# A change to a kernel

A Trainium2 kernel in raw Bass. Each change is traced through the code before it is run; then its result is given, and at the end why.

## The inputs

From the reference program:

~~~python
D_MODEL = 1024
BATCH = 1
SEQ = 256
DEPTH = 2
N_META = 16
N_A = DEPTH // 2
N_B = DEPTH - N_A
N_HEADS = 8
HEAD_DIM = D_MODEL // N_HEADS
D_FF = 2816
CONV_WIDTH = 3
BLOCK = 128
PAD = (-N_META) % BLOCK
LN_EPS = 1e-5
DEEPNORM_ALPHA = (2 * DEPTH) ** 0.25
DEEPNORM_BETA = (8 * DEPTH) ** -0.25
NEG_INF = -1e30
DEPTH_2 = 1
PAD_2 = BLOCK - N_META
EPS = 1e-6
NEG = -1e30
SSD_INNER = 2 * D_MODEL
SSD_HEADDIM = 64
SSD_HEADS = SSD_INNER // SSD_HEADDIM
SSD_GROUPS = 4
SSD_HPG = SSD_HEADS // SSD_GROUPS
SSD_STATE = 128
SSD_CONV = 4
SSD_XBC = SSD_INNER + 2 * SSD_GROUPS * SSD_STATE
ATT_HEADS = 16
ATT_KV_HEADS = 2
ATT_HEADDIM = 64
ATT_GQ = ATT_HEADS // ATT_KV_HEADS
WINDOW = 128
ATT_Q = ATT_HEADS * ATT_HEADDIM
ATT_KV = ATT_KV_HEADS * ATT_HEADDIM
REL_BUCKETS = 32
REL_MAX_DIST = 128
FFN_CONV = 3
N_BRANCH = 2
IN_WIDTHS = (SSD_INNER, SSD_XBC, SSD_HEADS, ATT_Q, ATT_KV, ATT_KV, D_MODEL, D_MODEL)
_drawn_inputs = setup_inputs
def setup_inputs(seed=0):
    out = dict(first_inputs(seed))
    for name, value in second_inputs(seed + 1).items():
        if name != "x":
            out[name + "_2"] = value
    return out
def setup_inputs(seed=0):
    import zlib
    import numpy as np
    out = dict(_drawn_inputs(seed))
    spreads = {}
    factors = {'ssd_conv_b_2': 7.92, 'attn_sinks_2': 8.0, 'gate_b_2': 2.719, 'ffn_conv_b_2': 8.0}
    for name, (base, spread) in spreads.items():
        noise = np.random.default_rng([zlib.crc32(name.encode()), seed]).standard_normal(out[name].shape)
        drawn = base * np.exp(spread * noise) if base else spread * noise
        out[name] = __import__('jax').numpy.asarray(drawn.astype(out[name].dtype))
    for name, factor in factors.items():
        out[name] = (out[name] * factor).astype(out[name].dtype)
    return out
~~~

## The kernel

This version passes the check below. Parts that the changes do not touch are left out, as marked.

~~~python
import math
from contextlib import ExitStack
import numpy as np
import concourse.bass as bass
from concourse import mybir
from concourse.alu_op_type import AluOpType as ALU
F32 = mybir.dt.float32
F32R = mybir.dt.float32r
ACT = mybir.ActivationFunctionType
AX = mybir.AxisListType
T = 272
NMETA = 16
D = 1024
KD = 8
FF = 2816
KF = 22
ALPHA = 4 ** 0.25
QT = ((0, 16), (16, 144), (144, 272))
ST = ((0, 128), (128, 256), (256, 272))
TS = 14
NV = T - TS
NEG = -1e30
STRIP = 384
MSTRIP = 288
# ... lines 25 to 31 left out
    def bucket(dist):
        d = np.maximum(dist, 0)
        big = 16 + (np.log(np.maximum(d, 16).astype(np.float32) / np.float32(16))
                    / np.float32(math.log(128 / 16)) * np.float32(16)).astype(np.int32)
        return np.where(d < 16, d, np.minimum(big, 31))
# ... lines 37 to 43 left out
PENDING = "freed by a side step that is still to come"
class Queue:
    def __init__(self, sem):
        self.items, self.sem, self.n = [], sem, 0
    def wait(self, *tickets):
        for t in tickets:
            if t is None:
                continue
            if isinstance(t, list):
                self.wait(*t)
            else:
                self.items.append(("wait", t[0], t[1]))
    def quiet(self, fn, *after):
        self.wait(*after)
        self.items.append(("run", fn, None, 0))
    def do(self, fn, *after):
        self.wait(*after)
        self.n += 1
        self.items.append(("run", fn, self.sem, 1))
        return (self.sem, self.n)
    def dma(self, fn, sem, *after):
        self.wait(*after)
        self.items.append(("run", fn, sem, 16))
    def place(self):
        inner = Queue(None)
        self.items.append(("place", inner))
        return inner
# ... lines 71 to 83 left out
def program(nc, A, out, scratch):
    ctx = ExitStack()
    with ctx:
        build(nc, A, out, scratch, ctx)
def build(nc, A, out, scratch, ctx):
    uid = [0]
    def sb(stack, shape, dt=F32):
        uid[0] += 1
        return stack.enter_context(nc.sbuf_tensor(f"t{uid[0]}", shape, dt))
    def sem(name):
        return ctx.enter_context(nc.semaphore(name))
    PE, AC, DV, GP, SP = (Queue(sem(f"s_{n}")) for n in ("pe", "act", "dve", "pool", "sp"))
    NR, NH, LA = 4, 3, 2
# ... lines 97 to 99 left out
    H = sb(ctx, [128, KD, T])
    XH = sb(ctx, [128, KD, T], F32R)
    XL = sb(ctx, [128, KD, T], F32R)
    PV = sb(ctx, [128, 4, 128])
# ... lines 104 to 109 left out
    RS = sb(ctx, [128, T])
    LNV = sb(ctx, [128, T])
    cc = sb(ctx, [128, 4])
    PS = [ctx.enter_context(nc.psum_tensor(f"ps{i}", [128, 512], F32)) for i in range(8)]
# ... lines 114 to 116 left out
    WF, FB, RB = sb(b1, [128, KD, 8]), sb(b1, [8, 1]), sb(b1, [32, 16])
    cstk = ExitStack()
    XC = sb(b1, [128, KD, T])
# ... lines 120 to 126 left out
    s_raw = [sem(f"s_raw{i}") for i in range(NR)]
    GP.wait((s_raw[0], 16))
    GP.dma(lambda e: e.dma_start(cm[:], A["c_cm"]), s_c)
    GP.dma(lambda e: e.dma_start(tri[:], A["c_tri"]), s_c)
    rows = [
        [("ln_gain", "l a (c p) -> (l a c) p"), ("ln_bias", "l a (c p) -> (l a c) p"),
# ... lines 133 to 141 left out
    for t, parts in enumerate(rows):
        for name, how in parts:
# ... lines 144 to 148 left out
            r0, n = nrow[t], v.shape[0]
            GP.dma(lambda e, t=t, r0=r0, n=n, v=v: e.dma_start(prow[r0:r0 + n, t, :], v), s_p)
            col[key] = (t, r0)
            nrow[t] += n
            n_p += 16
    def pc(key, i):
        t, r0 = col[key]
        return PV[:, t, r0 + i:r0 + i + 1]
    s_f, s_b = sem("s_f"), sem("s_b")
    GP.dma(lambda e: e.dma_start(WF[:], A["kv_w"][:, 2048:2056].rearrange("(k p) c -> p k c", p=128)), s_f)
    GP.dma(lambda e: e.dma_start(FB[:], A["f_bias"].rearrange("(p a) -> p a", a=1)), s_f)
    GP.dma(lambda e: e.dma_start(RB[:], A["rel_bias_2"]), s_f)
    m_c = DV.do(lambda e: e.memset(mean1[:], 1.0 / 1024))
    DV.do(lambda e: e.memset(mean5[:], 1.0 / 512))
# ... lines 163 to 201 left out
    def run_side(n):
        while n > 0 and side:
            side.pop(0)()
            n -= 1
    pair, ring, credit = [0], [(0, 2)], [0.0]
    cur = [0]
    def gemm(src, nk, c0, nch, xs, n0, n1, evac):
        pair[0] = (pair[0] + 1) % len(ring[0])
        b0 = cur[0] = ring[0][pair[0]]
        N = n1 - n0
# ... lines 212 to 214 left out
        for kg in range(0, nk, 8):
            g = min(8, nk - kg)
            n, hi, lo, ready = unit(src[kg * 128:(kg + g) * 128, c0:c0 + 128 * nch], g, 128 * nch)
            spots = [(AC.place(), DV.place())]
            if kg == 0:
# ... lines 220 to 250 left out
    def advance(share):
        if not side:
            credit[0] = 0.0
            return
        credit[0] += rate[0] * share / 24
        while credit[0] >= 1:
            credit[0] -= 1
            run_side(1)
    def drain():
        run_side(len(side) + 1000)
    def split(src, hi, lo, *after):
        a = AC.do(lambda e: e.activation(hi, src, ACT.Copy), *after)
        d = DV.do(lambda e: e.tensor_tensor(lo, src, hi.bitcast(F32), ALU.subtract), a, *after)
        return [a, d]
    def ptr(o, i, rows):
        return lambda e: e.transpose(o, i, ident[0:rows, 0:rows])
    def copy_act(o, i, scale=1.0):
        return lambda e: e.activation(o, i, ACT.Copy, scale=scale)
    def fn_act(o, i, f, **kw):
        return lambda e: e.activation(o, i, f, **kw)
    def tt(o, a, b, op):
        return lambda e: e.tensor_tensor(o, a, b, op)
    def stt(o, a, s, b, op0, op1):
        return lambda e: e.scalar_tensor_tensor(out=o, in0=a, scalar=s, in1=b, op0=op0, op1=op1)
    def ts(o, a, s1, s2, op0, op1=None):
        if op1 is None:
            return lambda e: e.tensor_scalar(o, a, s1, None, op0)
        return lambda e: e.tensor_scalar(o, a, s1, s2, op0, op1)
    def mm(o, a, b, st=True, sp=True):
        return lambda e: e.matmul(o, a, b, start=st, stop=sp)
    def now():
        return [(q.sem, q.n) for q in (PE, AC, DV, GP) if q.n]
    xs = []
    h_t = [None] * KD
# ... lines 285 to 296 left out
    def params(t):
        n = nrow[t]
        k = PE.do(ptr(PS[6][:, 0:n], prow[0:n, t, :], n), (s_p, n_p), bank[6])
        bank[6] = AC.do(copy_act(PV[:, t, 0:n], PS[6][:, 0:n]), k)
        p_t.append(bank[6])
        prow_done.append(k)
    for t in range(4):
        side.append(lambda t=t: params(t))
    fence = now()
    cstk.close()
    R = sb(b1, [128, KD, T])
    SQ = sb(b1, [128, 4, T])
    KXH = sb(b1, [128, KD, T], F32R)
    KXL = sb(b1, [128, KD, T], F32R)
    r_free = [list(fence) + [prow_done]]
    acc_t, last_t = [None], [None]
    def residual(j, n0):
        def evac(ps, tk):
            free = []
            for m in range(2):
                k = 2 * j + m
                t = DV.do(stt(R[:, k, n0:T], H[:, k, n0:T], ALPHA, ps[m], ALU.mult, ALU.add),
                          tk[m], h_t[k], r_free[0])
                free.append(t)
# ... lines 321 to 330 left out
    def rstd(psum, tk, eps, n):
        a = AC.do(fn_act(LNV[:, 0:n], psum, ACT.Ln, bias=cc[:, eps:eps + 1]), tk, m_c)
        return a, AC.do(fn_act(RS[:, 0:n], LNV[:, 0:n], ACT.Exp, scale=-0.5), a)
    def layer_norm(i, hi, lo, n0=0, spread=False):
        drain()
        res, d, a1, c_t, t = [], [None] * KD, [None] * KD, [None] * 4, {}
        mean, var = PS[7][:, n0:T], PS[6][:, n0:T]
        def means():
            AC.do(fn_act(cc[:, 3:4], cc[:, 2:3], ACT.Ln), m_c)
            PE.quiet(mm(mean, mean1[:], LNV[:, n0:T], True, False), acc_t[0], bank[7])
            PE.quiet(mm(mean, mean1[:], R[:, 6, n0:T], False, False), last_t[0][0])
            t["mean"] = PE.do(mm(mean, mean1[:], R[:, 7, n0:T], False, True), last_t[0][1])
        def centre(j):
            s = slice(2 * j, 2 * j + 2)
            m = mean.unsqueeze(1).to_broadcast([128, 2, T - n0])
            c_t[j] = DV.do(tt(XC[:, s, n0:T], R[:, s, n0:T], m, ALU.subtract), t["mean"], r_free[0])
            q = slice(2 * (j % 2), 2 * (j % 2) + 2)
            t["sq", j] = AC.do(fn_act(SQ[:, q, n0:T], XC[:, s, n0:T], ACT.Square), c_t[j], t.get(("var", j - 2)))
            bank[7] = c_t[j]
        def variance(j):
            for k in (2 * j, 2 * j + 1):
                f = mm(var, mean1[:], SQ[:, k % 4, n0:T], k == 0, k == KD - 1)
                t["var", j] = PE.do(f, t["sq", j], bank[6] if k == 0 else None)
        def root():
            bank[6], t["r"] = rstd(var, t["var", 3], 0, T - n0)
        def scale(k):
            d[k] = DV.do(tt(XC[:, k, n0:T], XC[:, k, n0:T], RS[:, 0:T - n0], ALU.mult), t["r"], c_t[k // 2])
        def high(k):
            g, b = pc("ln_gain", 8 * i + k), pc("ln_bias", 8 * i + k)
            a1[k] = AC.do(fn_act(hi[:, k, n0:T], XC[:, k, n0:T], ACT.Identity, scale=g, bias=b), d[k], p_t)
        def whole(k):
            g, b = pc("ln_gain", 8 * i + k), pc("ln_bias", 8 * i + k)
            h_t[k] = AC.do(fn_act(H[:, k, n0:T], XC[:, k, n0:T], ACT.Identity, scale=g, bias=b), d[k])
            if hi is not None:
                l = DV.do(tt(lo[:, k, n0:T], H[:, k, n0:T], hi[:, k, n0:T].bitcast(F32), ALU.subtract), h_t[k])
                res.append((hi[:, k, :], lo[:, k, :], a1[k], l))
            if k == KD - 1:
                r_free[0] = [c_t[-1], t["var", 3], h_t[k], l if hi is not None else None]
# ... lines 369 to 377 left out
            drain()
        return res
    def ffn(wg, wu, wd, xs, n0=0):
        with ExitStack() as st:
            fence = now()
            HH, HL = sb(st, [128, KF, T], F32R), sb(st, [128, KF, T], F32R)
            SG = [sb(st, [128, 2, T]) for _ in range(2)]
            hid = []
            sg_t, hp_free = [None, None], [fence, fence]
            ring[0] = (0, 2, 4)
            for j in range(11):
                s = j % 2
                def evac_g(ps, tk):
                    sg_t[s] = [AC.do(fn_act(SG[s][:, m, n0:T], ps[m], ACT.Silu), tk[m], hp_free[s]) for m in range(2)]
                    return sg_t[s]
                def evac_u(ps, tk):
                    free = [DV.do(stt(SG[s][:, m, n0:T], SG[s][:, m, n0:T], 0.5, ps[m], ALU.mult, ALU.mult),
                                  tk[m], sg_t[s][m]) for m in range(2)]
                    hs = [split(SG[s][:, m, n0:T], HH[:, 2 * j + m, n0:T], HL[:, 2 * j + m, n0:T], free[m], fence)
                          for m in range(2)]
                    hp_free[s] = hs[0] + hs[1]
                    hid.extend((HH[:, 2 * j + m, :], HL[:, 2 * j + m, :], *hs[m]) for m in range(2))
                    return free
                gemm(wg, KD, 256 * j, 2, xs, n0, T, evac_g)
                gemm(wu, KD, 256 * j, 2, xs, n0, T, evac_u)
            drain()
            for j in range(4):
                gemm(wd, KF, 256 * j, 2, hid, n0, T, residual(j, n0))
            ring[0] = (0, 2)
    def short_conv(xs):
        with ExitStack() as st:
            fence = now()
            CH, CL = sb(st, [128, KD, T], F32R), sb(st, [128, KD, T], F32R)
            CT = [sb(st, [128, 2, T]) for _ in range(2)]
            Y = [sb(st, [128, 2, T]) for _ in range(2)]
            w_in = A["conv_w_in"][0]
            res = []
            u_free, y_free = [fence, fence], [fence, fence]
            ct, yt = [None], [None]
            for j in range(4):
                s = j % 2
                def evac_c(ps, tk):
                    ct[0] = [AC.do(copy_act(CT[s][:, m, :], ps[m]), tk[m], u_free[s]) for m in range(2)]
                    return ct[0]
                def evac_v(ps, tk):
                    u = [DV.do(tt(CT[s][:, m, :], CT[s][:, m, :], ps[m], ALU.mult), tk[m], ct[0][m]) for m in range(2)]
                    y = [DV.do(ts(Y[s][:, m, :], CT[s][:, m, :], pc("conv_w", 16 + 2 * j + m), None, ALU.mult),
                               u[m], p_t, y_free[s]) for m in range(2)]
                    for o in (1, 2):
                        y = [DV.do(stt(Y[s][:, m, o:T], CT[s][:, m, 0:T - o], pc("conv_w", 8 * (2 - o) + 2 * j + m),
                                       Y[s][:, m, o:T], ALU.mult, ALU.add), y[m]) for m in range(2)]
                    u_free[s] = y
                    yt[0] = y
                    return u
                def evac_b(ps, tk):
                    free = [DV.do(tt(Y[s][:, m, :], Y[s][:, m, :], ps[m], ALU.mult), tk[m], yt[0][m]) for m in range(2)]
                    hs = [split(Y[s][:, m, :], CH[:, 2 * j + m, :], CL[:, 2 * j + m, :], free[m], fence)
                          for m in range(2)]
                    y_free[s] = hs[0] + hs[1]
                    res.extend((CH[:, 2 * j + m, :], CL[:, 2 * j + m, :], *hs[m]) for m in range(2))
                    return free
                gemm(w_in, KD, 1024 + 256 * j, 2, xs, 0, T, evac_c)
                gemm(w_in, KD, 2048 + 256 * j, 2, xs, 0, T, evac_v)
                gemm(w_in, KD, 256 * j, 2, xs, 0, T, evac_b)
            for j in range(4):
                gemm(A["conv_w_out"][0], KD, 256 * j, 2, res, 0, T, residual(j, 0))
    ffn(A["ffn1_wg"][0], A["ffn1_wu"][0], A["ffn1_wd"][0], xs)
    xs = layer_norm(0, XH, XL)
    short_conv(xs)
    xs = layer_norm(1, XH, XL)
    ffn(A["ffn2_wg"][0], A["ffn2_wu"][0], A["ffn2_wd"][0], xs)
    kxs = layer_norm(2, KXH, KXL)
    fg = ExitStack()
    NCF = sb(fg, [128, T])
    NCH, NCL = sb(fg, [128, T], F32R), sb(fg, [128, T], F32R)
    CTT = sb(fg, [128, 3, 8])
    xf = XC[:, :, :].rearrange("p a c -> p (a c)")
    rf = R[:, :, :].rearrange("p a c -> p (a c)")
    CB = [xf[:, 0:528], xf[:, 528:1056]]
    Z8, L8 = xf[0:8, 1056:1328], xf[0:8, 1328:1600]
    XM, SMK = rf[0:16, 0:1024], rf[0:16, 1024:1024 + STRIP + MSTRIP]
    HOT = SQ[0:32, :, :].rearrange("p a c -> p (a c)")[:, 0:STRIP + MSTRIP]
    s_nc = []
    v = {}
    fence = now()
    GP.dma(lambda e: e.dma_start(XM, A["meta_tokens_2"]), s_b, fence)
    GP.dma(lambda e: e.dma_start(HOT, A["c_hot"]), s_b)
    GP.dma(lambda e: e.dma_start(SMK, A["c_smask"]), s_b)
    v["zero"] = [DV.do(lambda e, b=b: e.memset(b, 0.0), fence) for b in CB]
    def logits(k):
        v["t"] = PE.do(mm(PS[6][0:8, 0:T], WF[:, k, :], H[:, k, :], k == 0, k == KD - 1),
                       (s_f, 48), h_t[k], bank[6] if k == 0 else None)
    def logits_out():
        v["z"] = v["t"] = AC.do(fn_act(Z8, PS[6][0:8, 0:T], ACT.Identity, bias=FB[:, 0:1]), v["t"])
        bank[6] = v["z"]
    def softplus_steps(z, n, tmp, v):
        def s1():
            v["t"] = AC.do(fn_act(tmp, z, ACT.Abs), v["t"])
        def s2():
            v["t"] = AC.do(fn_act(tmp, tmp, ACT.Exp, scale=-1.0), v["t"])
        def s3():
            v["t"] = AC.do(fn_act(tmp, tmp, ACT.Ln, bias=cc[0:n, 2:3]), v["t"], m_c)
        return [s1, s2, s3]
    def log_gate():
        v["t"] = DV.do(stt(CB[0][0:8, 256:256 + T], Z8, 0.0, L8, ALU.min, ALU.subtract), v["t"], v["zero"])
    def cumsum_steps(bufs, n, v):
        def add(i, s):
            a, b = bufs[i], bufs[1 - i]
            v["t"] = DV.do(tt(b[0:n, 256:256 + T], a[0:n, 256:256 + T], a[0:n, 256 - s:256 - s + T], ALU.add), v["t"])
        return [lambda i=i: add(i % 2, 1 << i) for i in range(9)]
    C = CB[1][:, 256:256 + T]
    def gates_out():
        v["a"] = AC.do(fn_act(NCF[:], C, ACT.Copy, scale=-1.0), v["t"])
    def gates_split():
        s_nc.extend(split(NCF[:], NCH[:], NCL[:], v["a"]))
    def gates_T():
        for i, (q0, q1) in list(enumerate(QT))[1:]:
            k = PE.do(ptr(PS[6][0:q1 - q0, 8 * i:8 * i + 8], C[0:8, q0:q1], 8), v["t"], bank[6])
        bank[6] = AC.do(copy_act(CTT[:, 1:3, :], PS[6][:, 8:24].rearrange("p (a c) -> p a c", a=2)), k)
        s_nc.append(bank[6])
    def meta2():
        for k in range(KD):
            t = PE.do(ptr(PS[6][:, 16 * k:16 * k + 16], XM[:, k * 128:(k + 1) * 128], 16), (s_b, 48), bank[6])
        t = DV.do(lambda e: e.tensor_copy(H[:, :, 0:16], PS[6][:, 0:128].rearrange("p (k t) -> p k t", k=KD)),
                  t, v["z"])
        bank[6] = t
        h_t[:] = [[x, t] for x in h_t]
        r_free[0] = r_free[0] + [t] + s_nc
    WS = STRIP + MSTRIP
    sv = scratch
    def strips():
        k = PE.do(mm(PS[6][0:16, 0:STRIP], RB[:], HOT[:, 0:STRIP]), (s_b, 48), (s_f, 48), bank[6])
        k2 = PE.do(mm(PS[7][0:16, 0:MSTRIP], RB[:], HOT[:, STRIP:]), bank[7])
        d = DV.do(tt(SMK[:, 0:STRIP], SMK[:, 0:STRIP], PS[6][0:16, 0:STRIP], ALU.add), k)
        d2 = DV.do(tt(SMK[:, STRIP:], SMK[:, STRIP:], PS[7][0:16, 0:MSTRIP], ALU.add), k2)
        bank[6], bank[7] = d, d2
        GP.dma(lambda e: e.dma_start(sv.rearrange("q h j -> h q j"),
                                     SMK.unsqueeze(1).to_broadcast([16, 128, WS])), s_b, d, d2)
        r_free[0] = r_free[0] + [(s_b, 64)]
    side += [lambda k=k: logits(k) for k in range(KD)] + [logits_out]
    side += softplus_steps(Z8, 8, L8, v) + [log_gate] + cumsum_steps(CB, 8, v)
    side += [gates_out, gates_split, gates_T, meta2, strips]
    ffn(A["ffn1_wg"][1], A["ffn1_wu"][1], A["ffn1_wd"][1], kxs, NMETA)
    xs = layer_norm(3, XH, XL, NMETA, spread=True)
    def zero_pad(bufs, fence):
        return [DV.do(lambda e, b=b: e.memset(b[:], 0.0), fence) for b in bufs]
    class Softmax:
        def __init__(self, st, fence, tiles):
            self.tiles = tiles
            self.SS = [sb(st, [128, 432]) for _ in range(2)]
            self.P = [sb(st, [128, 432]) for _ in range(3)]
            self.PT0 = [sb(st, [128, T]) for _ in range(1)]
            self.PT1 = [sb(st, [128, 256]) for _ in range(1)]
            self.PT2 = [sb(st, [128, 128]) for _ in range(1)]
            self.MX = [sb(st, [128, 3]) for _ in range(2)]
            self.NM = [sb(st, [128, 3]) for _ in range(2)]
            self.SM = [sb(st, [128, 3]) for _ in range(2)]
            self.RC = [sb(st, [128, 3]) for _ in range(2)]
            self.init = zero_pad(self.MX + self.SM + self.PT0, fence)
            self.fence = fence
            self.p_free, self.s_free, self.pt_free = [None] * 3, [None] * 2, None
            self.p_t, self.ex_t = [None] * 3, [None] * 2
        COLS = ((416, 432), (272, 416), (0, 272))
        def reduce_exp(self, h, s_t, sink=None):
            i, P = h % 2, self.P[h % 3]
            SS, MX, NM, SM = (x[i] for x in (self.SS, self.MX, self.NM, self.SM))
            mx = []
            for q in self.tiles:
                c0, c1 = self.COLS[q]
                n = 16 if q == 0 else 128
                mx.append(DV.do(lambda e, c0=c0, c1=c1, n=n, q=q: e.tensor_reduce(
                    MX[0:n, q:q + 1], SS[0:n, c0:c1], AX.X, ALU.max), s_t[q], self.init))
            if sink is None:
                nm = DV.do(ts(NM[:], MX[:], -1.0, None, ALU.mult), mx)
            else:
                nm = DV.do(ts(NM[:], MX[:], sink, -1.0, ALU.max, ALU.mult), mx)
            ex = []
            for q in self.tiles:
                c0, c1 = self.COLS[q]
                n = 16 if q == 0 else 128
                ex.append(AC.do(fn_act(P[0:n, c0:c1], SS[0:n, c0:c1], ACT.Exp, bias=NM[0:n, q:q + 1],
                                       accum_out=SM[0:n, q:q + 1]), nm, self.p_free[h % 3], self.fence))
            self.s_free[i] = ex
            es = None
            if sink is not None:
                es = AC.do(fn_act(MX[:], NM[:], ACT.Exp, bias=sink), nm)
            self.ex_t[i] = ex, es
        def normalise(self, h):
            i, P = h % 2, self.P[h % 3]
            MX, SM, RC = (x[i] for x in (self.MX, self.SM, self.RC))
            ex, es = self.ex_t[i]
            if es is not None:
                ex = [DV.do(tt(SM[:], SM[:], MX[:], ALU.add), es, ex)]
            rc = [DV.do(lambda e: e.reciprocal(RC[:, 1:3], SM[:, 1:3]), ex)]
            if 0 in self.tiles:
                rc.append(DV.do(lambda e: e.reciprocal(RC[0:16, 0:1], SM[0:16, 0:1])))
            pt = []
            for q in self.tiles:
                c0, c1 = self.COLS[q]
                n = 16 if q == 0 else 128
                pt.append(DV.do(ts(P[0:n, c0:c1], P[0:n, c0:c1], RC[0:n, q:q + 1], None, ALU.mult), rc))
            self.p_t[h % 3] = pt
        def transposes(self, h):
            P = self.P[h % 3]
            PE.wait(self.p_t[h % 3], bank[6])
            t0 = 16
            if 0 in self.tiles:
                t0 = 0
                PE.quiet(ptr(PS[6][0:16, 0:16], P[0:16, 416:432], 16))
            PE.quiet(ptr(PS[6][0:16, 16:144], P[:, 272:288], 128))
            PE.quiet(ptr(PS[6][0:16, 144:272], P[:, 0:16], 128))
            k6 = PE.do(ptr(PS[6][:, 272:400], P[:, 144:272], 128))
            a0 = AC.do(copy_act(self.PT0[0][0:16, t0:272], PS[6][0:16, t0:272]), k6, self.pt_free, self.init)
            a2 = AC.do(copy_act(self.PT2[0][:], PS[6][:, 272:400]), k6)
            bank[6] = a2
            return [a0, a2]
        def transposes2(self, h):
            P = self.P[h % 3]
            PE.quiet(ptr(PS[7][:, 0:128], P[:, 288:416], 128), bank[7])
            k7 = PE.do(ptr(PS[7][:, 128:256], P[:, 16:144], 128))
            self.p_free[h % 3] = k7
            a1 = DV.do(lambda e: e.tensor_copy(self.PT1[0][:], PS[7][:, 0:256]), k7, self.pt_free, self.fence)
            bank[7] = a1
            return [a1]
    def pipeline(h, a, n, b, b2, re, c, heads=8):
        r = []
        for step, x in ((a, h), (n, h - 1), (c, h - 3), (re, h), (b, h - 2), (b2, h - 2)):
            if 0 <= x < heads:
                r.append(lambda step=step, x=x: step(x))
        return r
    with ExitStack() as st:
        fence = now()
        OH, OL = sb(st, [128, KD, T], F32R), sb(st, [128, KD, T], F32R)
        QF, KF_, VF = ([sb(st, [128, 2, T]) for _ in range(2)] for _ in range(3))
        VM = [sb(st, [128, 3, 128]) for _ in range(4)]
        sm = Softmax(st, fence, (2, 1))
        vm_init = zero_pad(VM, fence)
        heads = {}
        ores = [None] * 8
        qkv_free = [fence, fence]
        def step_a(h):
            p, m, i = (h // 2) % 2, h % 2, h % 2
            q, k, v = QF[p][:, m, :], KF_[p][:, m, :], VF[p][:, m, :]
            inq = heads[h // 2]
            e_r = identR[:, h:h + 1].to_broadcast([128, 128])
            PE.wait(inq, bank[4], s_nc, t_idr)
            PE.quiet(mm(PS[4][:, 0:T], q[:, 144:272], k, True, False))
            PE.quiet(mm(PS[4][:, 0:T], e_r, NCH[:, :], False, False))
            k4 = PE.do(mm(PS[4][:, 0:T], e_r, NCL[:, :], False, True))
            PE.wait(bank[5])
            PE.quiet(mm(PS[5][:, 0:144], q[:, 16:144], k[:, 0:144], True, False))
            PE.quiet(mm(PS[5][:, 0:144], e_r, NCH[:, 0:144], False, False))
            k5 = PE.do(mm(PS[5][:, 0:144], e_r, NCL[:, 0:144], False, True))
            s2 = DV.do(stt(sm.SS[i][:, 0:272], PS[4][:, 0:T], CTT[:, 2, h:h + 1], cm[:], ALU.add, ALU.add),
                       k4, sm.s_free[i], fence, (s_c, 32))
            s1 = DV.do(stt(sm.SS[i][:, 272:416], PS[5][:, 0:144], CTT[:, 1, h:h + 1], cm[:, 128:272],
                           ALU.add, ALU.add), k5)
            bank[4], bank[5] = s2, s1
            PE.wait(bank[6])
            for t, (k0, k1) in enumerate(QT):
                kv = PE.do(ptr(PS[6][0:k1 - k0, 128 * t:128 * t + 128], v[:, k0:k1], 128))
            vf = heads.get(("vm", h - 4))
            a = AC.do(copy_act(VM[h % 4][0:16, 0, :], PS[6][0:16, 0:128]), kv, vf, vm_init)
            b = AC.do(copy_act(VM[h % 4][:, 1:3, :], PS[6][:, 128:384].rearrange("p (t c) -> p t c", t=2)), kv, vf)
            bank[6] = b
            heads[("v", h)] = [a, b]
            if m == 1:
                qkv_free[p] = [kv]
            heads[("s", h)] = [None, s1, s2]
        def step_re(h):
            sm.reduce_exp(h, heads[("s", h)])
        def step_b(h):
            heads[("pt", h)] = sm.transposes(h)
        def step_b2(h):
            heads[("pt", h)] += sm.transposes2(h)
        def step_c(h):
            i = h % 2
            PE.wait(heads[("pt", h)], heads[("v", h)], bank[7])
            PE.quiet(mm(PS[7][:, 16:T], VM[h % 4][:, 0, :], sm.PT0[0][:, 16:T], True, False))
            PE.quiet(mm(PS[7][:, 16:T], VM[h % 4][:, 1, :], sm.PT1[0][:], False, False))
            t = PE.do(mm(PS[7][:, 144:T], VM[h % 4][:, 2, :], sm.PT2[0][:], False, True))
            sm.pt_free = t
            heads[("vm", h)] = t
            s = split(PS[7][:, 16:T], OH[:, h, 16:T], OL[:, h, 16:T], t, fence)
            bank[7] = s
            ores[h] = (OH[:, h, :], OL[:, h, :], *s)
        def take(dst, p, scale, key, n0):
            def evac(ps, tk):
                t = [AC.do(copy_act(dst[p][:, m, n0:T], ps[m], scale), tk[m], qkv_free[p]) for m in range(2)]
                heads[key] = heads.get(key, []) + t
                return t
            return evac
        def kv(j):
            gemm(A["kv_w"], KD, 256 * j, 2, kxs, 0, T, take(KF_, j % 2, 1.0, j, 0))
            gemm(A["kv_w"], KD, 1024 + 256 * j, 2, kxs, 0, T, take(VF, j % 2, 1.0, j, 0))
        rate[0] = 24
        kv(0)
        drain()
        rate[0] = 6
        for j in range(4):
            p = j % 2
            if j:
                kv(j)
            gemm(A["attn_w_q"][0], KD, 256 * j, 2, xs, NMETA, T, take(QF, p, 1.0 / math.sqrt(128), j, NMETA))
            if j:
                drain()
            side.extend(x for h in (2 * j, 2 * j + 1) for x in pipeline(h, step_a, sm.normalise, step_b, step_b2, step_re, step_c))
        side.extend(pipeline(8, step_a, sm.normalise, step_b, step_b2, step_re, step_c))
        side.extend(pipeline(9, step_a, sm.normalise, step_b, step_b2, step_re, step_c))
        side.extend(pipeline(10, step_a, sm.normalise, step_b, step_b2, step_re, step_c))
        drain()
        rate[0] = 2
        for j in range(4):
            gemm(A["attn_w_o"][0], KD, 256 * j, 2, ores, NMETA, T, residual(j, NMETA))
    xs = layer_norm(4, XH, XL, NMETA)
    fg.close()
    ffn(A["ffn2_wg"][1], A["ffn2_wu"][1], A["ffn2_wd"][1], xs, NMETA)
    layer_norm(5, None, None, NMETA)
    fence = now()
    b1.close()
    b2 = ExitStack()
    u_stk = ExitStack()
    SQ2 = sb(u_stk, [128, 4, T])
    UT = sb(u_stk, [128, KD, T])
    def rms_norm(key, n0, fence, emit):
        n = T - n0
        var_t, free = None, [fence, fence]
        for j in range(4):
            q = slice(2 * (j % 2), 2 * (j % 2) + 2)
            a = AC.do(fn_act(SQ2[:, q, 0:n], H[:, 2 * j:2 * j + 2, n0:T], ACT.Square),
                      h_t[2 * j], h_t[2 * j + 1], free[j % 2])
            for k in (2 * j, 2 * j + 1):
                f = mm(PS[6][:, 0:n], mean1[:], SQ2[:, k % 4, 0:n], k == 0, k == KD - 1)
                var_t = PE.do(f, a, bank[6] if k == 0 else None)
            free[j % 2] = var_t
        a, r = rstd(PS[6][:, 0:n], var_t, 1, n)
        bank[6] = a
        d = []
        for k in range(KD):
            d.append(DV.do(tt(UT[:, k, 0:n], H[:, k, n0:T], RS[:, 0:n], ALU.mult), r, h_t[k], fence))
        emit([UT[:, k, 0:n] for k in range(KD)], d, [pc(key, k) for k in range(KD)])
    def normed(key, n0, fence):
        res = []
        def emit(u, d, w):
            hi = [XH[:, k, n0:T] for k in range(KD)]
            a = [AC.do(fn_act(hi[k], u[k], ACT.Copy, scale=w[k]), d[k], p_t) for k in range(KD)]
            for k in range(KD):
                l = DV.do(stt(XL[:, k, n0:T], u[k], w[k], hi[k].bitcast(F32), ALU.mult, ALU.subtract), a[k])
                res.append((XH[:, k, :], XL[:, k, :], a[k], l))
        rms_norm(key, n0, fence, emit)
        return res
    us = normed("norm_mix_w_2", 0, fence)
    W_IN = A["w_in_2"][0]
    u_stk.close()
    Z0, X_0, DT0, Q0, K0, GS0, GA0 = 0, 2048, 5120, 5152, 6176, 6432, 7456
    ma = ExitStack()
    GA = sb(ma, [128, KD, NV])
    ZS = sb(ma, [128, 16, NV])
    fence0 = now()
    with ExitStack() as st:
        fence = now()
        AH, AL = sb(st, [128, KD, NV], F32R), sb(st, [128, KD, NV], F32R)
        SNK = sb(st, [128, 16])
        B2 = sb(st, [128, 16, 272])
        B1 = sb(st, [128, 16, 16])
        B0 = sb(st, [16, 16, 16])
        QR = [sb(st, [128, T]) for _ in range(8)]
        KZ = [[sb(st, [128, T]) for _ in range(2)] for _ in range(2)]
        VV = sb(st, [128, T])
        VM = sb(st, [128, 3, 128])
        sm = Softmax(st, fence, (2, 1, 0))
        sk = A["attn_sinks_2"]
        GP.dma(lambda e: e.dma_start(SNK[:], bass.AP(tensor=sk.tensor, offset=sk.offset, ap=[[0, 128], [1, 16]])),
               s_b, fence)
        PT_ = 16 * WS
        def shifted(off, nq, n):
            return bass.AP(tensor=sv.tensor, offset=sv.offset + off, ap=[[PT_ - 1, nq], [WS, 16], [1, n]])
        GP.dma(lambda e: e.dma_start(B2[:, :, 16:272], shifted(127, 128, 256)), s_b, (s_b, 64))
        GP.dma(lambda e: e.dma_start(B2[:, :, 0:16], shifted(STRIP + 271 - 144, 128, 16)), s_b)
        GP.dma(lambda e: e.dma_start(B1[:], shifted(STRIP + 271 - 16, 128, 16)), s_b)
        GP.dma(lambda e: e.dma_start(B0[:], shifted(STRIP + 271, 16, 16)), s_b)
        bias_in = (s_b, 64 + 80)
        kz_init = zero_pad([KZ[0][0], KZ[0][1], KZ[1][0], KZ[1][1], VM], fence)
        q_t = [None] * 8
        kv_t = []
        ares = [None] * 8
        def evac_q(j):
            def evac(ps, tk):
                t = [AC.do(copy_act(QR[2 * j + m][:], ps[m], 0.125), tk[m], fence) for m in range(2)]
                q_t[2 * j], q_t[2 * j + 1] = t
                return t
            return evac
        def evac_kv(ps, tk):
            for g in range(2):
                for par in range(2):
                    o = KZ[par][g][64 * par:64 * par + 64, :]
                    kv_t.append(AC.do(copy_act(o, ps[0][64 * g:64 * g + 64, :]), tk[0], kz_init))
            v = DV.do(lambda e: e.tensor_copy(VV[:], ps[1]), tk[1], fence)
            def vt():
                PE.wait(v, bank[6])
                for t, (k0, k1) in enumerate(QT):
                    k = PE.do(ptr(PS[6][0:k1 - k0, 128 * t:128 * t + 128], VV[:, k0:k1], 128))
                a = AC.do(copy_act(VM[0:16, 0, :], PS[6][0:16, 0:128]), k, kz_init)
                b = AC.do(copy_act(VM[:, 1:3, :], PS[6][:, 128:384].rearrange("p (t c) -> p t c", t=2)), k)
                bank[6] = b
                kv_t.extend([a, b])
            side.append(vt)
            return [kv_t[3], v]
        pts = {}
        def swa_a(h):
            c, par, g, i = h // 2, h % 2, h // 8, h % 2
            q, kz = QR[c], KZ[par][g]
            PE.wait(q_t[c], kv_t, bank[4])
            k4 = PE.do(mm(PS[4][:, 0:T], q[:, 144:272], kz[:]))
            PE.wait(bank[5])
            PE.quiet(mm(PS[5][:, 0:144], q[:, 16:144], kz[:, 0:144]))
            k5 = PE.do(mm(PS[5][0:16, 144:160], q[:, 0:16], kz[:, 0:16]))
            SS = sm.SS[i]
            s2 = DV.do(tt(SS[:, 0:272], PS[4][:, 0:T], B2[:, h, :], ALU.add), k4, bias_in, sm.s_free[i], fence)
            DV.do(tt(SS[:, 272:288], PS[5][:, 0:16], B1[:, h, :], ALU.add), k5)
            s1 = DV.do(tt(SS[:, 288:416], PS[5][:, 16:144], B2[:, h, 144:272], ALU.add))
            s0 = DV.do(tt(SS[0:16, 416:432], PS[5][0:16, 144:160], B0[:, h, :], ALU.add))
            bank[4], bank[5] = s2, s0
            pts[("s", h)] = [s0, s1, s2]
        def swa_re(h):
            sm.reduce_exp(h, pts[("s", h)], SNK[:, h:h + 1])
        def swa_b(h):
            pts[h] = sm.transposes(h)
        def swa_b2(h):
            pts[h] += sm.transposes2(h)
        def swa_c(h):
# ... lines 809 to 812 left out
            PE.quiet(mm(oo[:, 0:T], VM[:, 0, gs], sm.PT0[0][:], True, False))
            PE.quiet(mm(oo[:, 16:T], VM[:, 1, gs], sm.PT1[0][:], False, False))
            t = PE.do(mm(oo[:, 144:T], VM[:, 2, gs], sm.PT2[0][:], False, True))
            sm.pt_free = t
            pp = slice(64 * par, 64 * par + 64)
            s = split(oo[:, TS:T], AH[pp, c, :], AL[pp, c, :], t, fence)
# ... lines 819 to 823 left out
        def keep(dst, j, *after):
            def evac(ps, tk):
                return [AC.do(copy_act(dst[:, 2 * j + m, :], ps[m]), tk[m], *after) for m in range(2)]
            return evac
        gemm(W_IN, KD, K0, 2, us, 0, T, evac_kv)
# ... lines 829 to 845 left out
        def silu_z(k):
            z_t[k] = AC.do(fn_act(ZS[:, k, :], ZS[:, k, :], ACT.Silu), last)
        side += [lambda k=k: silu_z(k) for k in range(16)]
        rate[0] = 6
        def evac_ya(j):
            def evac(ps, tk):
                t = [DV.do(tt(GA[:, 2 * j + m, :], GA[:, 2 * j + m, :], ps[m], ALU.mult), tk[m], g_t[2 * j + m])
                     for m in range(2)]
                ga_t[2 * j:2 * j + 2] = t
                return t
            return evac
# ... lines 857 to 859 left out
    Y = None
    ys = ExitStack()
    fence = now()
    YB = sb(ys, [128, 16, NV])
    y_t = [None] * 16
    with ExitStack() as st:
        BC = sb(st, [128, 8, T])
        CBM = sb(st, [128, 4, 432])
        ZD = sb(st, [32, T])
        LD = sb(st, [32, T])
        DTB, AL_, DC, DC2 = sb(st, [32, 1]), sb(st, [32, 1]), sb(st, [128, 16]), sb(st, [128, 32])
        CSB = [sb(st, [128, 256 + T]) for _ in range(2)]
        CSH, CSL = sb(st, [128, T], F32R), sb(st, [128, T], F32R)
        DTT, NCT = sb(st, [128, 3, 32]), sb(st, [128, 3, 32])
        CY = [sb(st, [128, 2, T]) for _ in range(2)]
        XDT = [sb(st, [128, 3, 128]) for _ in range(2)]
        EX = [sb(st, [128, 432]) for _ in range(4)]
        s_d = sem("s_d")
        GP.dma(lambda e: e.dma_start(DTB[:], A["ssd_dt_bias_2"].rearrange("l p -> p l")), s_d, fence)
        GP.dma(lambda e: e.dma_start(AL_[:], A["ssd_a_log_2"].rearrange("l p -> p l")), s_d)
        dd = A["ssd_d_2"]
        GP.dma(lambda e: e.dma_start(
            DC2[:], bass.AP(tensor=dd.tensor, offset=dd.offset, ap=[[0, 128], [1, 32]])), s_d)
        d_in = (s_d, 48)
        dc_t = [AC.do(copy_act(DC[64 * a:64 * a + 64, :],
                               DC2[64 * a:64 * a + 64, :].rearrange("p (c a) -> p c a", a=2)[:, :, a]), d_in, fence)
                for a in range(2)]
# ... lines 887 to 889 left out
        def neg_a():
            a = AC.do(fn_act(AL_[:], AL_[:], ACT.Exp), d_in)
            w["a"] = DV.do(ts(AL_[:], AL_[:], -1.0, None, ALU.mult), a)
        def dt_done():
            w["dt"] = w["t"] = DV.do(stt(ZD[:], ZD[:], 0.0, LD[:], ALU.max, ALU.add), w["t"])
        def log_decay():
            w["t"] = DV.do(ts(CSB[0][0:32, 256:256 + T], ZD[:], AL_[:, 0:1], None, ALU.mult),
                           w["t"], w["a"], cs_zero)
        C = CSB[1][:, 256:256 + T]
        def decay_split():
            w["s"] = split(C, CSH[:], CSL[:], w["t"])
        def decay_T():
            PE.wait(bank[6], w["dt"], w["t"])
            for i, (t0, t1) in enumerate(ST):
                PE.quiet(ptr(PS[6][0:t1 - t0, 32 * i:32 * i + 32], ZD[:, t0:t1], 32))
                k = PE.do(ptr(PS[6][0:t1 - t0, 96 + 32 * i:128 + 32 * i], C[0:32, t0:t1], 32))
            r = []
            for o, dst, sc in ((0, DTT, 1.0), (96, NCT, -1.0)):
                r.append(AC.do(copy_act(dst[:, 0:2, :], PS[6][:, o:o + 64].rearrange("p (a c) -> p a c", a=2),
                                        sc), k, fence))
                r.append(AC.do(copy_act(dst[0:16, 2, :], PS[6][0:16, o + 64:o + 96], sc), k))
            bank[6] = r[-1]
            dt["t"] = r + w["s"]
        def evac_dt(ps, tk):
            z = w["t"] = AC.do(fn_act(ZD[:], ps[0][0:32, :], ACT.Identity, bias=DTB[:, 0:1]), tk[0], d_in, fence)
            side.extend(softplus_steps(ZD[:], 32, LD[:], w) + [dt_done, neg_a, log_decay]
                        + cumsum_steps(CSB, 32, w) + [decay_split, decay_T])
            return [z]
        def conv(ps, tk, c, dst, free):
            p = [pc("ssd_conv_w_2", 24 * 3 + c + m) for m in range(2)]
            y = [AC.do(fn_act(dst[m], ps[m], ACT.Copy, scale=p[m]), tk[m], p_t, free) for m in range(2)]
            for o in (1, 2, 3):
                y = [DV.do(stt(dst[m][:, o:T], ps[m][:, 0:T - o], pc("ssd_conv_w_2", 24 * (3 - o) + c + m),
                               dst[m][:, o:T], ALU.mult, ALU.add), y[m]) for m in range(2)]
            z = [AC.do(fn_act(dst[m], dst[m], ACT.Silu, bias=pc("ssd_conv_b_2", c + m)), y[m]) for m in range(2)]
            return y, z
# ... lines 926 to 929 left out
            def evac_bc(ps, tk):
                y, z = conv(ps, tk, 16 + 2 * j, [BC[:, 2 * j + m, :] for m in range(2)], fence)
                bc_t[2 * j:2 * j + 2] = z
                return y
            gemm(W_IN, KD, X_0 + 2048 + 256 * j, 2, us, 0, T, evac_bc)
        cb_t = [None] * 4
        def cb(g):
            b = 4 + g % 2
            B, C = BC[:, g, :], BC[:, 4 + g, :]
            PE.wait(bc_t[g], bc_t[4 + g], bank[b], bank[7])
            PE.quiet(mm(PS[b][:, 0:272], B[:, 0:128], C[:, :]))
            k1 = PE.do(mm(PS[b][:, 272:416], B[:, 128:256], C[:, 128:272]))
            k2 = PE.do(mm(PS[7][0:16, 0:16], B[:, 256:272], C[:, 256:272]))
            d = DV.do(tt(CBM[:, g, 0:416], PS[b][:, 0:416], tri[:, 0:416], ALU.mult), k1, fence, (s_c, 32))
            d2 = DV.do(tt(CBM[0:16, g, 416:432], PS[7][0:16, 0:16], tri[0:16, 416:432], ALU.mult), k2)
            bank[b], bank[7] = d, d2
            cb_t[g] = [d, d2]
# ... lines 947 to 951 left out
        def ssd_x(c):
# ... lines 953 to 958 left out
            src = PS[6][:, 0:256].rearrange("p (t h d) -> p t h d", t=2, h=2)
            d = DV.do(tt(o, src, DTT[:, 0:2, 2 * c:2 * c + 2].unsqueeze(3).to_broadcast([128, 2, 2, 64]), ALU.mult),
                      k, dt["t"], xdt_free[p])
            o2 = XDT[p][0:16, 2, :].rearrange("p (h d) -> p h d", h=2)
            s2 = PS[6][0:16, 256:384].rearrange("p (h d) -> p h d", h=2)
            d2 = DV.do(tt(o2, s2, DTT[0:16, 2, 2 * c:2 * c + 2].unsqueeze(2).to_broadcast([16, 2, 64]), ALU.mult), k)
            bank[6] = d2
            xd_t[c] = [d, d2]
        def ssd_e(h):
# ... lines 968 to 972 left out
            E = EX[i]
            DV.do(ts(E[:, 0:272], PS[b][:, 0:T], NCT[:, 0, h:h + 1], 0.0, ALU.add, ALU.min),
                  k, dt["t"], m_free[i], fence)
            c1 = DV.do(ts(E[:, 272:416], PS[b][:, 128:T], NCT[:, 1, h:h + 1], 0.0, ALU.add, ALU.min))
            c2 = DV.do(ts(E[0:16, 416:432], PS[b][0:16, 256:T], NCT[0:16, 2, h:h + 1], 0.0, ALU.add, ALU.min))
            bank[b] = c2
            e_t[h] = [AC.do(fn_act(E[:, 0:416], E[:, 0:416], ACT.Exp), c1),
                      AC.do(fn_act(E[0:16, 416:432], E[0:16, 416:432], ACT.Exp), c2)]
        def ssd_m(h):
            E, g = EX[h % 4], h // 8
            m_t[h] = [GP.do(tt(E[:, 0:416], E[:, 0:416], CBM[:, g, 0:416], ALU.mult), e_t[h], cb_t[g]),
                      GP.do(tt(E[0:16, 416:432], E[0:16, 416:432], CBM[0:16, g, 416:432], ALU.mult))]
        def ssd_y(c):
            p = c % 2
            PE.wait(bank[7], xd_t[c])
            for par in range(2):
                h = 2 * c + par
                M = EX[h % 4]
# ... lines 991 to 998 left out
            x = CY[(c // 2) % 2][:, c % 2, TS:T]
            d = DV.do(stt(YB[:, c, :], x, DC[:, c:c + 1], PS[7][:, TS:T], ALU.mult, ALU.add), k, dc_t, fence)
            bank[7] = d
            xs_free[(c // 2) % 2] = [d]
            y_t[c] = GP.do(tt(YB[:, c, :], YB[:, c, :], ZS[:, c, :], ALU.mult), d, z_t[c])
        drain()
        rate[0] = 12
        for j in range(8):
            def evac_xs(ps, tk):
                s = j % 2
                y, z = conv(ps, tk, 2 * j, [CY[s][:, m, :] for m in range(2)], xs_free[s])
                xs_t[2 * j], xs_t[2 * j + 1] = z
                return y
# ... lines 1012 to 1021 left out
        fence = now()
    fin = ExitStack()
    YH, YL = sb(fin, [128, 16, NV], F32R), sb(fin, [128, 16, NV], F32R)
    SY = sb(fin, [128, 4, NV])
    GS = sb(fin, [128, KD, NV])
# ... lines 1027 to 1029 left out
    def gn_sum(g):
        s = slice(4 * g, 4 * g + 4)
        a = AC.do(fn_act(SY[:], YB[:, s, :], ACT.Square), y_t[4 * g:4 * g + 4], fence, gn.get("sy"))
        PE.wait(a, bank[6])
        for k in range(4):
            t = PE.do(mm(PS[6][:, 0:NV], mean5[:], SY[:, k, :], k == 0, k == 3))
        gn["sy"] = t
        gn[g] = t
    def gn_rstd(g):
        s = slice(4 * g, 4 * g + 4)
        a, r = rstd(PS[6][:, 0:NV], gn[g], 1, NV)
        bank[6] = a
        rb = RS[:, 0:NV].unsqueeze(1).to_broadcast([128, 4, NV])
        gn[g] = DV.do(tt(YB[:, s, :], YB[:, s, :], rb, ALU.mult), r)
    def gn_out(k):
        w = pc("ssd_norm_w_2", k)
        a = AC.do(fn_act(YH[:, k, :], YB[:, k, :], ACT.Copy, scale=w), gn[k // 4])
        l = DV.do(stt(YL[:, k, :], YB[:, k, :], w, YH[:, k, :].bitcast(F32), ALU.mult, ALU.subtract), a)
        yres.append((YH[:, k, :], YL[:, k, :], a, l))
    for g in range(4):
        side.append(lambda g=g: gn_sum(g))
        side.append(lambda g=g: gn_rstd(g))
# ... lines 1052 to 1055 left out
    for j in range(4):
        def evac_gs(ps, tk):
            t = [AC.do(copy_act(GS[:, 2 * j + m, :], ps[m]), tk[m], fence) for m in range(2)]
            gs_t[2 * j:2 * j + 2] = t
            return t
# ... lines 1061 to 1067 left out
    for j in range(4):
        def evac_ys(ps, tk):
            t = [DV.do(tt(GS[:, 2 * j + m, :], GS[:, 2 * j + m, :], ps[m], ALU.mult), tk[m], gs_t[2 * j + m])
                 for m in range(2)]
            for m in range(2):
                k = 2 * j + m
                d = DV.do(tt(GS[:, k, :], GS[:, k, :], GA[:, k, :], ALU.add), t[m], ga_t[k])
                s = split(GS[:, k, :], XH[:, k, TS:T], XL[:, k, TS:T], d, x_free)
                mres.append((XH[:, k, :], XL[:, k, :], *s))
            return t
        gemm(A["w_ssd_branch_2"][0], 16, 256 * j, 2, yres, 0, NV, evac_ys)
    def add_h(j, n0):
        def evac(ps, tk):
            t = [DV.do(tt(H[:, 2 * j + m, n0:T], H[:, 2 * j + m, n0:T], ps[m], ALU.add), tk[m], h_t[2 * j + m])
                 for m in range(2)]
            h_t[2 * j:2 * j + 2] = t
            return t
        return evac
    for j in range(4):
        gemm(A["w_out_2"][0], KD, 256 * j, 2, mres, TS, T, add_h(j, TS))
    fence = now()
# ... lines 1089 to 1092 left out
    UT = sb(b2, [128, KD, T])
    us = normed("norm_ffn_w_2", TS, fence)
    NO = T - NMETA
    with ExitStack() as st:
        HH, HL = sb(st, [128, KF, NO], F32R), sb(st, [128, KF, NO], F32R)
        UP = [sb(st, [128, 2, NO]) for _ in range(2)]
        GT = [sb(st, [128, 2, NO]) for _ in range(2)]
# ... lines 1100 to 1102 left out
        def fw(tap, c):
            return pc("fw01", 44 * tap + c) if tap < 2 else pc("fw2", c)
        def conv3(ps, tk, c, dst, free):
            y = [AC.do(fn_act(dst[:, m, :], ps[m][:, 2:2 + NO], ACT.Identity, scale=fw(2, c + m),
                              bias=pc("ffn_conv_b_2", c + m)), tk[m], free) for m in range(2)]
            for o in (1, 0):
                y = [DV.do(stt(dst[:, m, :], ps[m][:, o:o + NO], fw(o, c + m), dst[:, m, :], ALU.mult, ALU.add),
                           y[m]) for m in range(2)]
            return y
        for j in range(11):
            s = j % 2
            def evac_g(ps, tk):
                y = conv3(ps, tk, 22 + 2 * j, GT[s], free[s])
                up_t[0] = [AC.do(fn_act(GT[s][:, m, :], GT[s][:, m, :], ACT.Silu), y[m]) for m in range(2)]
                return y
            def evac_u(ps, tk):
                y = conv3(ps, tk, 2 * j, UP[s], free[s])
                d = [DV.do(tt(UP[s][:, m, :], UP[s][:, m, :], GT[s][:, m, :], ALU.mult), y[m], up_t[0][m])
                     for m in range(2)]
                hs = [split(UP[s][:, m, :], HH[:, 2 * j + m, :], HL[:, 2 * j + m, :], d[m], fence) for m in range(2)]
                free[s] = hs[0] + hs[1]
                hid.extend((HH[:, 2 * j + m, :], HL[:, 2 * j + m, :], *hs[m]) for m in range(2))
                return y
# ... lines 1126 to 1129 left out
        fence = now()
    OT = sb(b2, [128, 2, D])
    FN = sb(b2, [128, 4, NO])
# ... lines 1133 to 1135 left out
    def emit(u, d, w):
        for k in range(KD):
            i, b = k % 4, 4 + k % 2
            a = AC.do(fn_act(FN[:, i, :], u[k], ACT.Copy, scale=w[k]), d[k], fn_free[i])
            PE.wait(a, bank[b])
            PE.quiet(ptr(PS[b][:, 0:128], FN[:, i, 0:128], 128))
            fn_free[i] = t = PE.do(ptr(PS[b][:, 128:256], FN[:, i, 128:256], 128))
            o = DV.do(lambda e, k=k, b=b: e.tensor_copy(OT[:, :, k * 128:k * 128 + 128],
                                                        PS[b][:, 0:256].rearrange("p (t c) -> p t c", t=2)), t, fence)
            bank[b] = o
            o_t.append(o)
# ... lines 1147 to 1155 left out
    def _(e):
        SP.run(e)
    @block.gpsimd
    def _(e):
        GP.run(e)
    @block.scalar
    def _(e):
        AC.run(e)
    @block.vector
    def _(e):
        DV.run(e)
    @block.tensor
    def _(e):
        PE.run(e)
def kernel(**inputs):
# ... lines 1171 to 1176 left out
    A = {n[3:]: nc.dram_tensor(n, a.shape, mybir.dt.from_np(a.dtype), kind="ExternalInput").ap()
         for n, a in arrays.items()}
    out = nc.dram_tensor("out_y", (1, 256, 1024), F32, kind="ExternalOutput").ap()
    scratch = nc.dram_tensor("strips", (128, 16, STRIP + MSTRIP), F32, kind="Internal").ap()
# ... lines 1181 to 1184 left out
~~~

## The check

Each version is built for the chip and then run in the instruction-level simulator with its race detector on. The run must end, and the outputs must be finite and agree with the reference within bounds. A version can fail by a data race, a semaphore race, a deadlock, NaN or inf, wrong values, a read of memory that it has not written, or a refusal by the build. The simulator fills memory that was never written with NaN and refuses most reads of bytes that still belong to an earlier tile.

## Change 1, to the kernel above

~~~diff
--- before.py
+++ after.py
@@ -575,7 +575,7 @@
             for q in self.tiles:
                 c0, c1 = self.COLS[q]
                 n = 16 if q == 0 else 128
-                pt.append(DV.do(ts(P[0:n, c0:c1], P[0:n, c0:c1], RC[0:n, q:q + 1], None, ALU.mult), rc))
+                pt.append(GP.do(ts(P[0:n, c0:c1], P[0:n, c0:c1], RC[0:n, q:q + 1], None, ALU.mult), rc))
             self.p_t[h % 3] = pt
         def transposes(self, h):
             P = self.P[h % 3]
~~~

### Trace

1. The diff has one hunk, in `Softmax.normalise`. The in-place scaling of `P[0:n, c0:c1]` by `RC[0:n, q:q + 1]` moves from queue DV to queue GP. The buffers are `P` (ring of 3), `RC` (ring of 2) and the tickets in `self.p_t`, which now name `s_pool` instead of `s_dve`. It serves both users: tiles (2, 1) for 8 heads, and tiles (2, 1, 0) for the 16-head attention.

2. Operand legality. `P` is [128, 432] fp32 and `RC` is [128, 3] fp32, both from `sb`, so both lie in SBUF. The ban on GpSimd in PSUM is not met. Slices are 128 x 272, 128 x 144 and 16 x 16, all starting at partition 0. The op is a plain multiply with a [n, 1] scalar. The Trainium skill states no ban on it for this engine, and elementwise fp32 work on GP is already in `ssd_m`.

3. Are `P` and `RC` ready when GP reads? The first reciprocal waits `ex`, which is the list of exp tickets, or the DV add that itself waits `es, ex`. GP waits `rc`, and with tile 0 that includes the second reciprocal's ticket. So exp on AC, then DV, then GP form a chain through semaphores for every slice.

4. Do the reads of scaled `P` follow? `transposes` opens with `PE.wait(self.p_t[h % 3], bank[6])`. `p_t` holds 2 or 3 `s_pool` tickets, numbered by `GP.do`. For heads 0, 1 and 7 of the first attention they are (1, 2), (3, 4) and (15, 16). Only GP's `do` items raise `s_pool` in the printed lines. The waits precede every transpose, and `transposes2` follows on the same PE queue.

5. GpSimd cores are not held together between instructions, as the Trainium skill's GPSIMD engine reference warns. Do the two or three scalings depend on each other? Columns 0:272, 272:416 and 416:432 are disjoint, each op is in place on its own partitions, and `RC` comes from DV behind a semaphore. No GP op reads what another GP op of that head wrote.

6. Suspicion: before the change `RC` was written and read on DV alone. The reciprocal of head h+2 rewrites `RC[h % 2]`; can it overtake GP's scaling of head h? Its own wait reaches `ex(h+2)`, which waits `p_free[(h+2) % 3]`, i.e. k7 of head h-1. That is not enough. By `pipeline`, slot h+2 emits a(h+2), n(h+1), c(h-1), re(h+2), b(h), b2(h); slot h+3 emits n(h+2).

7. In b2(h), DV gets the `PT1` copy waiting on `k7`. PE issued `k7` after its wait on `p_t(h)`. For h = 0: GP tickets 1, 2, then PE, then k7(0), then the DV copy in slot 2, then normalise(2) in slot 3. For h = 5: copy in slot 7, normalise(7) in slot 8. Heads 6 and 7 have no successor in the ring. The chain closes `RC`.

8. Is reuse of `P` ordered? exp(h+3) waits `self.p_free[h % 3]`, the k7 of head h, behind GP as above. In slot h+3, re(h+3) comes after b2(h) of slot h+2, so the ticket is already set. `SM` and `MX` are still read only by DV in this function; the next `nm` follows on DV, and exp waits it.

9. Reuse after the stack closes. `now()` lists `(PE, AC, DV, GP) if q.n`, so once `GP.n` is nonzero each fence carries GP's last ticket. The feed-forward that follows, the second `Softmax` and the SSD buffers all start from such a fence. Growth in space is zero.

10. Deadlock. GP also carries DMAs: `strips` before the first attention, `SNK`, `B2`, `B1`, `B0` before the second, and `s_d` loads later. Each sits in emission order, and the new GP waits name DV tickets already emitted. The bias loads precede the second attention's scalings, so `bias_in` is not held by them.

11. `AC.place()` and `DV.place()` could hold waits on weight loads emitted later. Would such a load stand behind a new GP wait? `unit` is left out. Yet `GP.wait((s_raw[0], 16))` stands ahead of GP's first printed DMA and before the gemms, so a slot-0 load issued by GP behind it could never start. That points to weights on another queue. The remaining slots cannot be settled from the print.

12. The second attention's scheduling (lines 829 to 845) and the opening of `swa_c` are left out. The printed methods are the same, so step 7 carries over if it uses `pipeline`.

13. Weighing. No fault was found. Values are the same product in fp32. The riskiest new access is GP's read of `RC[h % 2]` against the reciprocal of head h+2, closed by the `PT1` copy's wait on `k7` behind `PE.wait(self.p_t[h % 3], bank[6])`. A pass is expected; the residue is the unseen scheduling and load lines.

Verdict before the run: it passes the check (chance of passing: 90 in 100).

### Result

The version passed the check.

## Why change 1 passed

A near version failed with a data race:

~~~text
RaceCondition: Single-core race (core 0)
WRITE(t84) without proper synchronization with prior op READ(t84) which is Pool instruction #38, but this WRITE is only synchronized with Pool instructions through #37.
Prior Instruction I-613 :  PL TensorScalarPtr wait:S[s_dve]>=399 out=[dt.float32@t73_set:[[432, 128], [1, 272]]] in=[dt.float32@t73_set:[[432, 128], [1, 272]], dt.float32@t84_set+2:[[3, 128], [1, 1]]] op0=AluOpType.mult reverse0=False op1=AluOpType.bypass reverse1=False apply_transpose=False is_tensor_scalar_addr=False is_scalar_tensor_tensor=False is_tensor_tensor_scan=False negate_second_output=False  update:S[s_pool]++1
[cut]
~~~

From that version to this one:

~~~diff
--- before.py
+++ after.py
@@ -597,5 +597,5 @@
             k7 = PE.do(ptr(PS[7][:, 128:256], P[:, 16:144], 128))
             self.p_free[h % 3] = k7
-            a1 = AC.do(copy_act(self.PT1[0][:], PS[7][:, 0:256]), k7, self.pt_free, self.fence)
+            a1 = DV.do(lambda e: e.tensor_copy(self.PT1[0][:], PS[7][:, 0:256]), k7, self.pt_free, self.fence)
             bank[7] = a1
             return [a1]
~~~

The rule comes from the code: `RC` has two buffers, so the reciprocal of head h+2 on DV must not overwrite what GP still reads for head h.

In the first attention the weak place is head 5. For earlier heads, `step_a(h+3)` is emitted before the normalising of head h+2. Its DV add waits `k4`, issued on PE behind `PE.wait(self.p_t[h % 3], bank[6])` of head h. With 8 heads there is no `step_a(8)`. Head 7's exp waits only `p_free[1]`, the `k7` of head 4.

What remains is `a1 = DV.do(lambda e: e.tensor_copy(self.PT1[0][:], ...), k7, ...)`. It makes DV wait `k7` of head 5, hence both GP tickets of that head, before the reciprocal of head 7.

The near version has this copy on AC, so DV lacks that wait. Its message fits exactly. Counting allocations back from `RC`, `t84` is `RC[1]` and `t73` is `P[2]`. An odd head with h % 3 = 2 among 0 to 7 is head 5. Offset +2 is `RC[0:n, 2:3]`, its first scaling, Pool #38. "Only synchronized … through #37" is the end of head 4. The message does not print the writer, which is likely head 7's reciprocal.

On a chip. No chip run of this version is shown, and a pass in the simulator leaves that open.

The trace in hindsight. The forecast was right. Steps 6 and 7 decided it: `exp(h+2)` reaches only `k7` of head h-1, and the `PT1` copy supplies the missing wait. Their example h = 5, with the copy in slot 7 and the reciprocal in slot 8, is the very case in the message. Step 7 does not mention that `step_a(h+3)` also covers heads 0 to 4, so in the first attention the copy is indispensable only at head 5. Step 11 inferred the queue of the weight loads from a left-out `unit`, and step 12 assumed `pipeline` for the second attention. The pass settles in the simulator that neither hides a deadlock or race.

To carry over. When the reader of a small double-buffered operand moves to another queue, find for every head, the last ones above all, which wait on the writer's queue covers that read; at the pipeline's tail a covering step may no longer be emitted.
